# A change to a kernel

A Trainium2 kernel in raw Bass. Each change is traced through the code before it is run; then its result is given, and at the end why.

## The inputs

From the reference program:

~~~python
D_MODEL = 1024
BATCH = 1
SEQ = 512
DEPTH = 2
N_A_LAYERS = max(1, DEPTH // 2)
N_B_LAYERS = DEPTH - N_A_LAYERS
DIFF_HEADS = 8
DIFF_QK_DIM = 64
DIFF_V_DIM = 2 * DIFF_QK_DIM
T5_BUCKETS = 32
T5_MAX_DISTANCE = 128
MLA_HEADS = 16
MLA_QK_NOPE = 128
MLA_QK_ROPE = 64
MLA_V_DIM = 128
MLA_Q_LORA = 512
MLA_KV_LORA = 256
ROPE_BASE = 10000.0
D_FF = 2816
CONV_WIDTH = 3
PLE_DIM = 256
Q_BLOCK = 128
RMS_EPS = 1e-6
NEG_INF = -1e30
POS_OFFSET_MAX = 1024
DEPTH_2 = 1
HEAD_DIM = 64
NSA_HEADS = 8
NSA_KV_HEADS = 2
NSA_GROUP = NSA_HEADS // NSA_KV_HEADS
CMP_BLOCK = 32
CMP_STRIDE = 16
CMP_HIDDEN = 256
SLC_BLOCK = 64
N_SELECT = 16
WINDOW = 512
NSA_Q_BLOCK = 64
N_BRANCH = 3
CONV_CHANNELS = 256
CONV_WIDTH_2 = 31
GLA_HEADS = 4
GLA_KEY_DIM = 128
GLA_VALUE_DIM = 256
GLA_GATE_RANK = 16
GLA_TAU = 16.0
GLA_CHUNK = 64
REL_BUCKETS = 32
REL_MAX_DIST = 128
D_FF_2 = -(-8 * D_MODEL // (3 * 256)) * 256
EPS = 1e-6
NEG = -1e30
BIG = 1e30
D_IN = sum(IN_SPLITS)
def setup_inputs(seed=0):
    out = dict(first_inputs(seed))
    for name, value in second_inputs(seed + 1).items():
        if name != "x":
            out[name + "_2"] = value
    return out
def setup_inputs(seed=0):
    import zlib
    import numpy as np
    out = dict(_drawn_inputs(seed))
    spreads = {}
    factors = {'a_lam_k1': 8.0,
     'a_lam_q2': 8.0,
     'kv_norm': 4.376,
     'ckv_norm': 4.806,
     'k_nope_norm': 8.0,
     'k_pe_norm': 8.0,
     'b_cq_norm': 8.0,
     'b_q_nope_norm': 8.0,
     'b_q_pe_norm': 8.0,
     'ffn_conv_b': 3.396,
     'ple_norm': 5.78,
     'mix_norm_g_2': 2.68,
     'cmp_pos_k_2': 8.0,
     'cmp_w1_k_2': 3.303,
     'cmp_b1_k_2': 64.0,
     'cmp_w2_k_2': 3.269,
     'cmp_pos_v_2': 15.627,
     'cmp_b1_v_2': 64.0,
     'conv_b_2': 23.45,
     'conv_ln_g_2': 22.548,
     'conv_ln_b_2': 64.0,
     'gla_b_alpha_2': 8.0,
     'gla_norm_g_2': 7.083,
     'ple_norm_g_2': 200.0,
     'ffn_norm_g_2': 8.0,
     'p_2': 3.754,
     'ple_w_gate_2': 5.343,
     'ple_w_proj_2': 3.758}
    for name, (base, spread) in spreads.items():
        noise = np.random.default_rng([zlib.crc32(name.encode()), seed]).standard_normal(out[name].shape)
        drawn = base * np.exp(spread * noise) if base else spread * noise
        out[name] = jnp.asarray(drawn.astype(out[name].dtype))
    for name, factor in factors.items():
        out[name] = (out[name] * factor).astype(out[name].dtype)
    return out
~~~

## The kernel

This version passes the check below. Parts that the changes do not touch are left out, as marked.

~~~python
import math
from collections import namedtuple
from contextlib import ExitStack
import concourse.bass as bass
import numpy as np
from concourse import mybir
P = 128
S = 512
D = 1024
DC = D // P
NQ = S // P
FF = 2816
# ... lines 13 to 18 left out
BH, NOPE, ROPE = 16, 128, 64
QL, KVL = 512, 256
ROPE_BASE = 10000.0
CH, CKV, CD = 8, 2, 64
CMPB, CMPS, HID = 32, 16, 256
NCMP = S // CMPS - CMPB // CMPS + 1
# ... lines 25 to 28 left out
LEN = [(i + 1) * P for i in range(NQ)]
OFF = [sum(LEN[:i]) for i in range(NQ)]
CAUSAL = sum(LEN)
# ... lines 32 to 73 left out
c_turned c_tcopied c_pv c_otaken gl_alpha gl_abs gl_exp gl_ln gl_la gl_scale gl_scan gl_exps
# ... lines 75 to 78 left out
VEC_COLS = [("attn0", DC), ("attn1", DC), ("kv", DC), ("ffn0", DC), ("ffn1", DC), ("ple0", DC), ("ple1", DC),
# ... lines 80 to 93 left out
BAND = CH * 2 * S
# ... lines 95 to 98 left out
def wait(eng, sem, value):
    if not (isinstance(value, int) and value <= 0):
        eng.wait_ge(sem, value)
# ... lines 102 to 116 left out
def build_program(nc, a, out):
    with ExitStack() as ctx:
# ... lines 119 to 126 left out
        def sem(name):
            return ctx.enter_context(nc.semaphore(name))
        lin = ctx.enter_context(nc.psum_tensor("lin", [P, 2, 512], F32))
        scores = ctx.enter_context(nc.psum_tensor("scores", [P, 2, 512], F32))
        stat = ctx.enter_context(nc.psum_tensor("stat", [P, 512], F32))
        turn = ctx.enter_context(nc.psum_tensor("turn", [P, 2, 512], F32))
        obank = ctx.enter_context(nc.psum_tensor("obank", [P, 512], F32))
        h = sb("h", P, DC, S)
        g, g_hi = sb("g", P, DC, S, rounded="g_hi")
        low, g_lo = sb("low", P, DC, S, rounded="g_lo")
# ... lines 137 to 191 left out
        den = small[:, 32:48]
        f_hi = area_r("f_hi", 0, FC, S)
        f_lo = area_r("f_lo", FC * S, FC, S)
        f_u = area(2 * FC * S, 4, S + 2)
        f_c = area(2 * FC * S + 4 * (S + 2), 4, S)
        f_sg = area(2 * FC * S + 4 * (S + 2) + 4 * S, 2, S)
        p_gp = area(4096, 2, S)
        p_sg = area(4096 + 2 * S, 2, S)
        p_t = area(4096 + 4 * S, 2, S)
        p_hi = area_r("p_hi", 4096 + 6 * S, 2, S)
        p_lo = area_r("p_lo", 4096 + 8 * S, 2, S)
        at = DC * S
        b_g2_hi = area_r("b_g2_hi", at, DC, S); b_o = area(0, BH, S); at += DC * S
        b_o_hi = area_r("b_o_hi", at, BH, S); b_o_lo = area_r("b_o_lo", at + BH * S, BH, S)
        b_sc = g[:, :, :].rearrange("p (x i) s -> p x i s", x=2)
        b_cr = area(at, 7, S); b_raw = b_cr; at += 7 * S
        b_sq = b_ri = area(at, 5, S); at += 5 * S
        b_ckv_hi = area_r("b_ckv_hi", at, 2, S); at += 2 * S
        b_cq_hi = area_r("b_cq_hi", at, 4, S); at += 4 * S
        b_kp = area(at, S); at += S
        b_dsq = area(at, 7, S)
        b_qn = area(at, 2, 2, S); at += 4 * S
        b_kn = area(at, 2, 2, S); at += 4 * S
        b_qp = area(at, 2, S); at += 2 * S
        b_rt = area(at, 3, S); at += 3 * S
        b_g2_lo = area_r("b_g2_lo", at, DC, S)
        b_ckv_lo = area_r("b_ckv_lo", at, 2, S); at += 2 * S
        b_cq_lo = area_r("b_cq_lo", at, 4, S); at += 4 * S
        b_v = low[:, 0:4, :].rearrange("p (a b) s -> p a b s", a=2)
        b_pt = low[:, 4:8, :]
        at = 0
        c_sc = area(at, NQ, 2, S); c_gl = at; at += 8 * S
        c_z = area(at, 23, S); at += 23 * S
        c_ct = c_z[:, 8:16, :]
        c_hp = area(at, 2, S + CW - 1); at += 2 * (S + CW - 1)
        c_acc = area(at, 2, S); at += 2 * S
# ... lines 228 to 233 stand in the diff
        c_ga = area(at, NQ, 24); at += NQ * 24
        c_kc = area(at, 32); at += 32
        c_vc = area(at, 2, CD); at += 2 * CD
        c_hid = area(at, 4, 2 * NCMP); at += 4 * 2 * NCMP
        c_cs = area(at, CH, NQ, NCMP); at += CH * NQ * NCMP
        c_cden = area(at, CH * NQ); at += CH * NQ
        c_cmin = area(at, CH * NQ); at += CH * NQ
        c_small_end = at
        at = c_gl
        gl_qt = area(at, S); at += S
        gl_kt = area(at, S); at += S
        gl_kd = area(at, S); at += S
        gl_b = area(at, S); at += S
        gl_t = area(at, 2, S); at += 2 * S
        gl_s = area(at, 2, S); at += 2 * S
        at = DC * S + 23 * S + 2 * (S + CW - 1) + 2 * S
        gl_am = area(at, GH, NCH // 2, GCH); at += GH * NCH // 2 * GCH
        gl_kdt = area(at, NQ, P); at += S
        gl_vt = area(at, NQ, 2 * P); at += 2 * S
        gl_us = area(at, NCH, GV); at += NCH * GV
        gl_st = area(at, NCH, GV); at += NCH * GV
        gl_bds = area(at, NCH, 2 * P); at += NCH * 2 * P
        gl_o = area(at, 2, S); at += 2 * S
        gl_e = area(at, 3, S); at += 3 * S
        gl_reset = area(at, S); at += S
        gl_dn = small[:, 48:48 + NCH]
        w2c = sb("w2c", P, 4, CD)
        walpha = sb("walpha", P, P)
        landed = [sem("weights_landed_in_slot0"), sem("weights_landed_in_slot1")]
        q = Signals(*(sem(name) for name in SIGNALS))
        ab_dram = nc.dram_tensor("a_bias_by_distance", [P + 1, BAND], F32, kind="Internal").ap()
        g_dram = nc.dram_tensor("bias_by_distance", [P + 1, BAND], F32, kind="Internal").ap()
        block = ctx.enter_context(nc.Block())
        def end_stage(eng, n):
            eng.drain().then_inc(q.stage_end, 1)
            eng.wait_ge(q.stage_end, 3 * (n - 1))
# ... lines 270 to 284 left out
        def _(sp):
# ... lines 286 to 301 left out
            def a_bias_by_distance():
                bias_by_distance(0, ab_dram, a_grow, a_neg,
                                 [(a_bias[:, :, OFF[i]:OFF[i] + LEN[i]], S - LEN[i]) for i in range(NQ)])
            def c_bias_by_distance():
                bias_by_distance(1, g_dram, c_bias, neg, [(c_bias, 0)])
            for name, count, blocks, per in STREAM:
                src = a["w_" + name]
                def load(k, n, i, end):
                    wait(sp, q.weights_split, n - 1 + 2 * i if n >= 2 else 0)
# ... lines 311 to 315 left out
        def _(pe):
# ... lines 317 to 327 left out
            def tile(t, parity, w, first, rhs):
                wait(pe, q.tile_taken, t - 1)
                for k, (x_hi, x_lo) in enumerate(rhs):
                    hi, lo = (p_[:, (first + k) * P:(first + k + 1) * P] for p_ in w)
                    pe.matmul(lin[:, parity, :], hi, x_hi, start=k == 0, stop=False)
                    pe.matmul(lin[:, parity, :], hi, x_lo, start=False, stop=False)
                    mm = pe.matmul(lin[:, parity, :], lo, x_hi, start=False, stop=k == len(rhs) - 1)
# ... lines 335 to 372 left out
            def turn_weights(src, i, dst_bank):
                for j in range(i + 1):
                    mm = pe.transpose(dst_bank[:, j * P:(j + 1) * P], src[:, j * P:(j + 1) * P], ident)
                return mm
            pe.wait_ge(q.table_in, 48)
            for hd in range(AH):
                b = (scores[:, 0, :], scores[:, 1, :], turn[:, 0, :], turn[:, 1, :])[hd % 4]
# ... lines 380 to 385 left out
            def a_step(s, par, proj, attn, tail):
# ... lines 387 to 390 left out
                def score(k):
                    if attn:
# ... lines 393 to 395 left out
                        wait(pe, q.a_biased, 4 * hd + k)
                        for c in range(2):
                            rows = slice(64 * c, 64 * c + 64)
                            mm = pe.matmul(scores[:, c, 0:LEN[i]], a_qk[rows, 1 - par, 0, i * P:(i + 1) * P],
                                           a_qk[rows, 1 - par, 1, 0:LEN[i]], start=True, stop=True)
                        mm.then_inc(q.a_scored, 1)
                def sums(j):
                    if proj:
                        pe.wait_ge(q.a_squared, 2 * s + j + 1)
                        wait(pe, q.a_logged, 2 * s + j)
                        if j == 0:
                            wait(pe, q.a_ologged, s - 1 if tail else 0)
# ... lines 408 to 422 left out
                if proj:
                    pe.wait_ge(q.tile_taken, TILE["a_qkv"] + 3 * s + 3)
                    wait(pe, q.a_otaken, s - 1)
                    for j in range(NQ):
                        mm = pe.transpose(obank[:, j * P:(j + 1) * P], a_raw[:, 2, j * P:(j + 1) * P], ident)
                    mm.then_inc(q.a_vturned, 1)
                if attn:
                    hd = s - 1
                    for k in range(NQ):
                        i = NQ - 1 - k
                        pe.wait_ge(q.a_weights, 4 * hd + k + 1)
                        wait(pe, q.a_tcopied, 4 * hd + k - 1)
                        turn_weights(a_sc[:, i, 0, :], i, turn[:, k % 2, :]).then_inc(q.a_turned, 1)
                    pe.wait_ge(q.a_vcopied, s + 1 if proj else AH)
                    pe.wait_ge(q.a_tcopied, 4 * hd + 4)
                    for j in range(NQ):
                        mm = pe.matmul(obank[:, j * P:S], a_v[:, 1 - par, j, :], a_pt[:, j, j * P:S],
# ... lines 440 to 455 left out
            for n, (tiles, m) in enumerate((((0, 1), ones), ((2,), ones64), ((3, 4, 5, 6), ones))):
                pe.wait_ge(q.bd_squared, tiles[-1] + 1)
                wait(pe, q.bd_logged, n)
# ... lines 459 to 462 left out
            pe.matmul(obank[:, :], rot, b_rt[:, 0, :], start=True, stop=True).then_inc(q.bd_rotated, 1)
            end_stage(pe, 5)
            def b_step(s, par, proj, attn):
# ... lines 466 to 472 left out
                def score(x, i):
                    if attn:
# ... lines 475 to 478 left out
                        wait(pe, q.b_biased, n - 1)
                        qb = slice(i * P, (i + 1) * P)
                        rows = slice(64 * x, 64 * x + 64)
                        pe.matmul(scores[:, i % 2, 0:LEN[i]], b_qn[:, 1 - par, x, qb], b_kn[:, 1 - par, x, 0:LEN[i]],
                                  start=True, stop=False)
                        pe.matmul(scores[:, i % 2, 0:LEN[i]], b_qp[rows, 1 - par, qb], b_kp[rows, 0:LEN[i]],
                                  start=False, stop=True).then_inc(q.b_scored, 1)
                def sums(j):
                    if proj:
                        pe.wait_ge(q.b_squared, 5 * s + j + 1)
                        wait(pe, q.b_logged, 5 * s + j)
# ... lines 490 to 494 left out
                if proj:
                    pe.wait_ge(q.b_normed, 5 * s + 3)
                    wait(pe, q.b_otaken, 2 * s - 2)
                    wait(pe, q.b_vcopied, 2 * s)
                    pe.matmul(obank[:, :], rot, b_rt[:, 0, :], start=True, stop=True).then_inc(q.b_rotated, 1)
                score(1, 3)
                if proj:
                    for x in range(2):
# ... lines 503 to 507 left out
                        for j in range(NQ):
                            mm = pe.transpose(obank[:, j * P:(j + 1) * P], b_raw[:, 5 + x, j * P:(j + 1) * P], ident)
                        mm.then_inc(q.b_vturned, 1)
                if attn:
                    for x in range(2):
                        n = 8 * (s - 1) + 4 * x
                        for i in range(NQ):
                            pe.wait_ge(q.b_weights, n + i + 1)
                            wait(pe, q.b_tcopied, n + i - 1)
                            turn_weights(b_sc[:, x, i, :], i, turn[:, i % 2, :]).then_inc(q.b_turned, 1)
                        pe.wait_ge(q.b_tcopied, n + 4)
                        if x == 0:
                            pe.wait_ge(q.b_vcopied, 2 * s + 2 if proj else 2 * B_PAIRS)
                            wait(pe, q.b_otaken, 2 * s - 2)
                        else:
                            pe.wait_ge(q.b_otaken, 2 * s - 1)
                        for j in range(NQ):
                            mm = pe.matmul(obank[:, j * P:S], b_v[:, 1 - par, x, j * P:(j + 1) * P], b_pt[:, j, j * P:S],
# ... lines 526 to 536 left out
            for hd in range(CH):
                b = (scores[:, 0, :], scores[:, 1, :], turn[:, 0, :], turn[:, 1, :])[hd % 4]
# ... lines 539 to 545 left out
            for k in range(8):
# ... lines 547 to 550 left out
                for c in range(8):
                    for x in range(2):
                        mm = pe.matmul(lin[:, t % 2, 0:2 * NCMP], w[x][:, c * P:(c + 1) * P].bitcast(F32),
                                       c_zp[:, k // 4, 8 * (k % 2) + c, :], start=c == 0 and x == 0,
                                       stop=c == 7 and x == 1)
                mm.then_inc(q.tile_done, 1)
            for k in range(NQ):
                mm = pe.transpose(stat[:, k * P:(k + 1) * P], c_z[:, 22, k * P:(k + 1) * P], ident)
            mm.then_inc(q.gates_turned, 1)
            for x in range(2):
                for j in range(NQ):
                    mm = pe.transpose(turn[:, x, j * P:(j + 1) * P], c_z[:, 6 + x, j * P:(j + 1) * P], ident)
                mm.then_inc(q.c_vturned, 1)
            pe.wait_ge(q.hid_act, 4)
            for x in range(2):
                for c in range(2):
                    mm = pe.matmul(obank[64 * x:64 * x + 64, 0:NCMP], w2c[:, c, :],
                                   c_hid[:, c, x * NCMP:(x + 1) * NCMP], start=c == 0, stop=c == 1)
            mm.then_inc(q.kc_made, 1)
            pe.wait_ge(q.kc_copied, 1)
            for x in range(2):
                for c in range(2):
                    mm = pe.matmul(obank[0:NCMP, x * CD:(x + 1) * CD], c_hid[:, 2 + c, x * NCMP:(x + 1) * NCMP],
                                   w2c[:, 2 + c, :], start=c == 0, stop=c == 1)
            mm.then_inc(q.kc_made, 1)
            pe.wait_ge(q.kc_copied, 3)
            for kv in range(2):
                for t in range(4):
                    for i in range(NQ):
                        hd = 4 * kv + t
                        at_ = (t * NQ + i) * NCMP
                        mm = pe.matmul(scores[:, kv, at_:at_ + NCMP], c_z[64 * kv:64 * kv + 64, t, i * P:(i + 1) * P],
                                       c_kc[64 * kv:64 * kv + 64, 0:NCMP], start=True, stop=True)
                mm.then_inc(q.cc_scored, 1)
            for hd in range(CH):
                pe.wait_ge(q.cc_scaled, 1)
                pe.wait_ge(q.c_vcopied, 2)
                wait(pe, q.cc_copied, hd - 1)
                for i in range(NQ):
# ... lines 590 to 606 stand in the diff
                    if s < CH:
                        rows = slice(64 * (s // 4), 64 * (s // 4) + 64)
                        wait(pe, q.c_biased, 4 * s + k)
                        for x in range(2):
# ... lines 611 to 624 stand in the diff
            for hd in range(GH):
                rows = slice(GK * hd, GK * hd + GK)
                b = (scores[:, 0, :], scores[:, 1, :], turn[:, 0, :], turn[:, 1, :])[hd]
                for n in range(NCH):
                    ch = slice(n * GCH, (n + 1) * GCH)
                    mm = pe.matmul(b[64 * (n % 2):64 * (n % 2) + 64, (n // 2) * GCH:(n // 2 + 1) * GCH],
                                   gl_kt[rows, ch], gl_qt[rows, ch], start=True, stop=True)
                mm.then_inc(q.gl_att, 1)
            for j in range(NQ):
                mm = pe.transpose(obank[:, j * P:(j + 1) * P], gl_kd[:, j * P:(j + 1) * P], ident)
            mm.then_inc(q.gl_kdt, 1)
            for x in range(2):
                for j in range(NQ):
                    mm = pe.transpose(lin[:, x, j * P:(j + 1) * P], c_z[:, 18 + x, j * P:(j + 1) * P], ident)
                mm.then_inc(q.gl_kdt, 1)
            pe.wait_ge(q.gl_kdc, 3)
            pe.wait_ge(q.gl_attc, 4)
            for n in range(NCH):
                rows = slice(64 * (n % 2), 64 * (n % 2) + 64)
                b = (scores[:, 0, :], scores[:, 1, :])[n % 2]
                if n >= 2:
                    pe.wait_ge(q.gl_uc, 4 * (n - 1))
                mm = pe.matmul(b[:, 0:2 * P], gl_kdt[rows, n // 2, :], gl_vt[rows, n // 2, :], start=True, stop=True)
                mm.then_inc(q.gl_u, 1)
            pe.wait_ge(q.gl_mask, 2)
            for x in range(2):
                for odd in range(2):
                    rows = slice(64 * odd, 64 * odd + 64)
                    b = (lin[:, 0, :], lin[:, 1, :], turn[:, 0, :], turn[:, 1, :])[2 * x + odd]
                    for y in range(2):
                        for n2 in range(NCH // 2):
                            mm = pe.matmul(b[64 * y:64 * y + 64, n2 * GCH:(n2 + 1) * GCH],
                                           gl_vt[rows, n2, (2 * x + y) * GV:(2 * x + y + 1) * GV],
                                           gl_am[rows, 2 * x + y, n2, :], start=True, stop=True)
                    mm.then_inc(q.gl_out, 1)
            pe.wait_ge(q.gl_bd, 4)
            for x in range(2):
                b = (stat, obank)[x]
# ... lines 663 to 666 left out
            for x in range(2):
                pe.wait_ge(q.gl_sq, x + 1)
                pe.wait_ge(q.gl_sum, 2)
                wait(pe, q.gl_log, x)
# ... lines 671 to 677 left out
            for x in range(2):
                mm = pe.matmul(obank[:, :], ones, gl_s[:, x, :], start=x == 0, stop=x == 1)
# ... lines 680 to 691 left out
        def _(ve):
# ... lines 693 to 704 left out
            def residual(name):
                t = TILE[name]
                if name in ("ffn0_out", "ffn1_out", "ffn2_out", "b_wo"):
                    with ve.Fori(0, DC) as i:
                        for u in range(2):
                            ve.wait_ge(q.tile_done, 2 * i + t + u + 1)
                            wait(ve, q.tile_taken, 2 * i + t + u)
                            ve.tensor_tensor(h[:, i, :], lin[:, (t + u) % 2, :], h[:, i, :], ALU.add)\
                                .then_inc(q.tile_taken, 1)
                    return
                with ve.Fori(0, DC // 2) as i:
                    for u in range(2):
                        ve.wait_ge(q.tile_done, 2 * i + t + u + 1)
                        ve.tensor_tensor(h[:, 2 * i + u, :], lin[:, (t + u) % 2, :], h[:, 2 * i + u, :], ALU.add)\
                            .then_inc(q.tile_taken, 1)
            def take(t, par, dst):
                ve.wait_ge(q.tile_done, t + 1)
                ve.tensor_tensor(dst, lin[:, par, :], r[:, :], ALU.mult).then_inc(q.tile_taken, 1)
            def bias_of_any_positions():
# ... lines 724 to 728 left out
                for i in range(NQ):
                    ve.tensor_scalar(a_dist[:, OFF[i]:OFF[i] + LEN[i]], posf[:, 0:LEN[i]], -1.0, posq[:, i:i + 1],
                                     ALU.mult, ALU.add).then_inc(q.bias_built, 1)
                    for hd in range(AH):
                        ve.tensor_scalar(a_bias[:, hd, OFF[i]:OFF[i] + LEN[i]], maskt[:, S - LEN[i]:S],
# ... lines 734 to 752 left out
            def conv_ffn(n):
# ... lines 754 to 756 left out
                def pair(i, u):
                    for j in range(2):
                        k = 2 * u + j
                        ve.wait_ge(q.tile_done, t0 + k + 1 + 4 * i)
                        wait(ve, q.f_first, f0 + 4 * i + k - 3)
                        ve.tensor_tensor(f_u[:, k, 2:S + 2], lin[:, (t0 + k) % 2, :], r[:, :], ALU.mult)\
# ... lines 763 to 783 left out
            def ple(n):
# ... lines 785 to 791 left out
                def one(i, j):
                    b = j % 2
                    ve.wait_ge(q.tile_done, t0 + 2 * j + 1 + 8 * i)
                    ve.tensor_tensor(p_gp[:, b, :], lin[:, (t0 + 2 * j) % 2, :], r[:, :], ALU.mult)\
# ... lines 796 to 798 left out
                    ve.tensor_tensor(p_t[:, b, :], lin[:, (t0 + 2 * j + 1) % 2, :], p_sg[:, b, :], ALU.mult)\
# ... lines 800 to 813 left out
            for hd in range(AH):
                ve.wait_ge(q.g_made, hd + 1)
                b = (scores[:, 0, :], scores[:, 1, :], turn[:, 0, :], turn[:, 1, :])[hd % 4]
# ... lines 817 to 855 left out
            def a_step(s, par, proj, attn, tail):
# ... lines 857 to 860 left out
                def biased(k):
                    if attn:
                        n, i = 4 * hd + k, NQ - 1 - k
                        ve.wait_ge(q.a_scored, n + 1)
                        wait(ve, q.a_turned, n - 3)
                        bias = a_bias[:, hd, OFF[i]:OFF[i] + LEN[i]] if isinstance(hd, int) else \
                            a_bias[:, bass.ds(hd, 1), OFF[i]:OFF[i] + LEN[i]].rearrange("p a l -> p (a l)")
                        ve.scalar_tensor_tensor(out=a_sc[:, i, :, 0:LEN[i]], in0=scores[:, :, 0:LEN[i]],
                                                scalar=-(AQK ** -0.5),
                                                in1=bias.unsqueeze(1).broadcast_to([P, 2, LEN[i]]),
                                                op0=ALU.mult, op1=ALU.subtract).then_inc(q.a_biased, 1)
                        ve.wait_ge(q.a_biased, n + 1)
                        ve.tensor_reduce(nmax[:, 2 * i:2 * i + 2], a_sc[:, i, :, 0:LEN[i]], AX.X, ALU.min)\
                            .then_inc(q.a_min, 1)
                def weights_(k):
                    if attn:
# ... lines 877 to 882 left out
                        ve.tensor_scalar(a_sc[:, i, 0, 0:LEN[i]], a_sc[:, i, 0, 0:LEN[i]], d[:, 0:1], None, ALU.mult)\
# ... lines 884 to 886 left out
                        ve.scalar_tensor_tensor(out=a_sc[:, i, 0, 0:LEN[i]], in0=a_sc[:, i, 1, 0:LEN[i]],
                                                scalar=d[:, 1:2], in1=a_sc[:, i, 0, 0:LEN[i]], op0=ALU.mult,
# ... lines 889 to 912 left out
                if attn:
                    ve.wait_ge(q.a_pv, s)
                    ve.tensor_copy(a_rawo, obank[:, :]).then_inc(q.a_otaken, 1)
# ... lines 916 to 923 left out
            gains("kv", b_g2_hi, b_g2_lo, q.h_gained2)
# ... lines 925 to 945 left out
            ve.tensor_tensor(b_rt[:, 1, :], obank[:, :], sinb[:, :], ALU.mult).then_inc(q.bd_terms, 1)
# ... lines 947 to 950 left out
            def b_step(s, par, proj, attn):
                def take_(j):
                    if proj:
                        ve.wait_ge(q.tile_done, TILE["b_pair"] + 7 * s + j + 1)
                        ve.tensor_copy(b_raw[:, j, :], lin[:, (TILE["b_pair"] + 7 * par + j) % 2, :])\
                            .then_inc(q.tile_taken, 1)
                def biased(x, i):
                    if attn:
                        n = 8 * (s - 1) + 4 * x + i
                        ve.wait_ge(q.b_scored, n + 1)
                        wait(ve, q.b_turned, n - 7)
                        ve.scalar_tensor_tensor(out=b_sc[:, x, i, 0:LEN[i]], in0=scores[:, i % 2, 0:LEN[i]],
                                                scalar=-((NOPE + ROPE) ** -0.5), in1=maskt[:, S - LEN[i]:S],
                                                op0=ALU.mult, op1=ALU.subtract).then_inc(q.b_biased, 1)
                        ve.wait_ge(q.b_biased, n + 1)
                        ve.tensor_reduce(nmax[:, 4 * x + i:4 * x + i + 1], b_sc[:, x, i, 0:LEN[i]], AX.X, ALU.min)\
                            .then_inc(q.b_min, 1)
                def weights_(x, i):
                    if attn:
# ... lines 970 to 974 left out
                        ve.tensor_scalar(b_sc[:, x, i, 0:LEN[i]], b_sc[:, x, i, 0:LEN[i]], d, None, ALU.mult)\
# ... lines 976 to 988 left out
                if proj:
                    ve.wait_ge(q.b_rotated, s + 1)
                    ve.tensor_tensor(b_rt[:, 1, :], obank[:, :], sinb[:, :], ALU.mult).then_inc(q.b_terms, 1)
# ... lines 992 to 995 left out
                if attn:
                    for x in range(2):
                        ve.wait_ge(q.b_pv, 2 * s - 1 + x)
                        ve.tensor_copy(b_o[:, 2 * (s - 1) + x, :], obank[:, :]).then_inc(q.b_otaken, 1)
# ... lines 1000 to 1009 left out
            for hd in range(CH):
                ve.wait_ge(q.g_made, AH + hd + 1)
                b = (scores[:, 0, :], scores[:, 1, :], turn[:, 0, :], turn[:, 1, :])[hd % 4]
# ... lines 1013 to 1015 left out
            def c_take(j, jj):
                ve.wait_ge(q.tile_done, t0 + j + 1)
                ve.tensor_tensor(c_z[:, j, :], lin[:, (t0 + jj) % 2, :], r[:, :], ALU.mult).then_inc(q.tile_taken, 1)
# ... lines 1019 to 1028 left out
            for k in range(4):
                z = c_z[:, 8 + k, :].rearrange("p (n l) -> p l n", l=CMPS)
                for half in range(2):
                    rows = slice(64 * half, 64 * half + 64)
                    for over in range(2):
                        pos = vec[rows, VEC["cmp_pos"] + 16 * (k // 2) + 8 * over:VEC["cmp_pos"] + 16 * (k // 2) + 8 * over + 8]
                        ins = ve.tensor_tensor(c_zp[rows, k // 2, 8 * over:8 * over + 8, (k % 2) * NCMP:(k % 2 + 1) * NCMP],
                                               z[rows, half::2, over:over + NCMP],
                                               pos.unsqueeze(2).broadcast_to([64, 8, NCMP]), ALU.add)
                        ins.then_inc(q.zp_made, 1)
            for k in range(4):
                t = TILE["c_cmp"] + 2 * k
                ve.wait_ge(q.tile_done, t + 1)
                ve.tensor_copy(c_hid[:, k, :], lin[:, t % 2, 0:2 * NCMP]).then_inc(q.tile_taken, 1)
                ve.wait_ge(q.tile_done, t + 2)
                ve.wait_ge(q.tile_taken, t + 1)
                ve.tensor_tensor(c_hid[:, k, :], lin[:, (t + 1) % 2, 0:2 * NCMP], c_hid[:, k, :], ALU.add)\
# ... lines 1046 to 1049 left out
            for i in range(NQ):
                n = min(NCMP, 7 + 8 * i)
# ... lines 1052 to 1055 left out
            ve.tensor_copy(c_kc[:, 0:NCMP], obank[:, 0:NCMP]).then_inc(q.kc_copied, 1)
            ve.wait_ge(q.kc_made, 2)
            for x in range(2):
                ve.tensor_copy(c_vc[0:NCMP, x, :], obank[0:NCMP, x * CD:(x + 1) * CD]).then_inc(q.kc_copied, 1)
            for kv in range(2):
                ve.wait_ge(q.cc_scored, kv + 1)
                ve.scalar_tensor_tensor(
                    out=c_cs[:, 4 * kv:4 * kv + 4, :, :].rearrange("p h i n -> p (h i n)"), in0=scores[:, kv, 0:4 * NQ * NCMP],
                    scalar=-(CD ** -0.5), in1=c_cb[:, 4 * kv:4 * kv + 4, :, :].rearrange("p h i n -> p (h i n)"),
                    op0=ALU.mult, op1=ALU.subtract).then_inc(q.cc_biased, 1)
            ve.wait_ge(q.cc_biased, 2)
            cs3 = c_cs[:, :, :, :].rearrange("p h i n -> p (h i) n")
            ve.tensor_reduce(c_cmin, cs3, AX.X, ALU.min).then_inc(q.cc_reduced, 1)
            ve.wait_ge(q.cc_reduced, 1)
            ve.tensor_tensor(cs3, cs3, c_cmin.unsqueeze(2).broadcast_to([P, CH * NQ, NCMP]), ALU.subtract)\
                .then_inc(q.cc_reduced, 1)
            ve.wait_ge(q.cc_exped, 1)
            ve.tensor_reduce(c_cden, cs3, AX.X, ALU.add).then_inc(q.cc_reduced, 1)
            ve.wait_ge(q.cc_reduced, 3)
            ve.reciprocal(c_cden, c_cden).then_inc(q.cc_recip, 1)
            ve.wait_ge(q.cc_recip, 1)
            ve.wait_ge(q.gates_made, 1)
            d3 = c_cden.rearrange("p (h i) -> p h i", i=NQ)
            ve.tensor_tensor(d3, d3, c_ga[:, :, :].rearrange("p i (h b) -> p h i b", b=3)[:, :, :, 0], ALU.mult)\
                .then_inc(q.cc_recip, 1)
            ve.wait_ge(q.cc_recip, 2)
            ve.tensor_scalar(d3[:, :, 0], d3[:, :, 0], v1("first_block"), None, ALU.mult).then_inc(q.cc_recip, 1)
            ve.wait_ge(q.cc_recip, 3)
            ve.tensor_tensor(cs3, cs3, c_cden.unsqueeze(2).broadcast_to([P, CH * NQ, NCMP]), ALU.mult)\
                .then_inc(q.cc_scaled, 1)
            end_stage(ve, 10)
            def conv_tap(k):
                x, j = k % 2, k // 2
                if j == 0:
                    ve.wait_ge(q.c_glu, 3)
                    ve.tensor_scalar(c_acc[:, x, :], c_hp[:, x, 0:S], v1("dw", CW * x), v1("dw_b", x), ALU.mult,
                                     ALU.add).then_inc(q.conv_step, 1)
                elif j < CW:
# ... lines 1094 to 1099 stand in the diff
                ve.wait_ge(q.c_exped, 2 * n + 2)
                ve.reciprocal(d, d).then_inc(q.c_recip, 1)
                ve.wait_ge(q.c_recip, n + 1)
                ve.tensor_tensor(d, d, c_ga[:, i, 3 * s + 1:3 * s + 3], ALU.mult).then_inc(q.c_gated, 1)
                ve.wait_ge(q.c_gated, n + 1)
                for x in range(2):
# ... lines 1106 to 1111 stand in the diff
                    wait(ve, q.c_turned, 2 * n - 6)
                    ve.scalar_tensor_tensor(out=c_sc[:, i, :, 0:LEN[i]], in0=scores[:, :, 0:LEN[i]], scalar=-(CD ** -0.5),
                                            in1=c_bias[:, s:s + 1, S - LEN[i]:S].broadcast_to([P, 2, LEN[i]]),
                                            op0=ALU.mult, op1=ALU.subtract).then_inc(q.c_biased, 1)
                    ve.wait_ge(q.c_biased, n + 1)
                    ve.tensor_reduce(nmax[:, 2 * i:2 * i + 2], c_sc[:, i, :, 0:LEN[i]], AX.X, ALU.min).then_inc(q.c_min, 1)
                    if n:
# ... lines 1119 to 1130 stand in the diff
            ve.memset(gl_reset.rearrange("p (n c) -> p n c", c=GCH)[:, :, 0:1], 0.0).then_inc(q.gl_scale, 1)
            ve.memset(gl_bds[:, :, :], 0.0).then_inc(q.gl_scale, 1)
            ve.wait_ge(q.gl_ln, 1)
            ve.scalar_tensor_tensor(out=gl_b, in0=gl_e[:, 1, :], scalar=0.0, in1=gl_e[:, 0, :], op0=ALU.min,
                                    op1=ALU.subtract).then_inc(q.gl_la, 1)
            ve.wait_ge(q.gl_la, 1)
            ve.tensor_scalar(gl_e[:, 0, :], gl_b, 1.0 / TAU, None, ALU.mult).then_inc(q.gl_la, 1)
            ve.wait_ge(q.gl_la, 2)
            ve.wait_ge(q.gl_scale, 3)
            ve.tensor_tensor_scan(gl_b, gl_reset, gl_e[:, 0, :], 0.0, ALU.mult, ALU.add).then_inc(q.gl_scan, 1)
            ve.wait_ge(q.gl_scan, 1)
            b3 = gl_b.rearrange("p (n c) -> p n c", c=GCH)
            ve.tensor_tensor(gl_e[:, 0, :].rearrange("p (n c) -> p n c", c=GCH), b3[:, :, GCH - 1:GCH].broadcast_to([P, NCH, GCH]),
                             b3, ALU.subtract).then_inc(q.gl_scan, 1)
            ve.wait_ge(q.gl_exps, 4)
            ve.scalar_tensor_tensor(out=gl_qt, in0=c_z[:, 16, :], scalar=GK ** -0.5, in1=gl_t[:, 0, :], op0=ALU.mult,
                                    op1=ALU.mult).then_inc(q.gl_prod, 1)
            ve.tensor_tensor(gl_kt, c_z[:, 17, :], gl_t[:, 1, :], ALU.mult).then_inc(q.gl_prod, 1)
            ve.tensor_tensor(gl_kd, c_z[:, 17, :], gl_e[:, 1, :], ALU.mult).then_inc(q.gl_prod, 1)
            for hd in range(GH):
                b = (scores[:, 0, :], scores[:, 1, :], turn[:, 0, :], turn[:, 1, :])[hd]
                ve.wait_ge(q.gl_att, hd + 1)
                ve.tensor_copy(gl_am[:, hd, :, :].rearrange("p n c -> p (n c)"), b[:, 0:NCH // 2 * GCH])\
                    .then_inc(q.gl_attc, 1)
            ve.wait_ge(q.gl_kdt, 1)
            ve.tensor_copy(gl_kdt[:, :, :].rearrange("p j c -> p (j c)"), obank[:, :]).then_inc(q.gl_kdc, 1)
            for x in range(2):
                ve.wait_ge(q.gl_kdt, 2 + x)
                ve.tensor_copy(gl_vt[:, :, x * P:(x + 1) * P], lin[:, x, :].rearrange("p (j c) -> p j c", c=P))\
                    .then_inc(q.gl_kdc, 1)
            for n in range(NCH):
                b = (scores[:, 0, :], scores[:, 1, :])[n % 2]
                ve.wait_ge(q.gl_u, n + 1)
                for hd in range(GH):
                    rows = slice(GK * hd, GK * hd + GK)
                    ve.tensor_copy(gl_us[rows, n, :], b[rows, hd * GV:(hd + 1) * GV]).then_inc(q.gl_uc, 1)
            ve.wait_ge(q.gl_uc, 4 * NCH)
# ... lines 1168 to 1176 left out
            for x in range(2):
                ve.wait_ge(q.gl_out, 5 + x)
                ve.tensor_copy(gl_o[:, x, :], (stat, obank)[x][:, :]).then_inc(q.gl_sum, 1)
            for x in range(2):
                for odd in range(2):
                    b = (lin[:, 0, :], lin[:, 1, :], turn[:, 0, :], turn[:, 1, :])[2 * x + odd]
# ... lines 1183 to 1186 left out
            for x in range(2):
# ... lines 1188 to 1192 left out
                ve.tensor_tensor(low[:, 6 + x, :], gl_t[:, x, :], c_z[:, 20 + x, :], ALU.mult)
# ... lines 1194 to 1202 left out
            out_lows(DC + BH, low, g_hi, g_lo, range(DC))
# ... lines 1204 to 1208 left out
            def gated(i, u):
                ve.wait_ge(q.tile_done, t0 + 2 * u + 1 + 4 * i)
                ve.tensor_tensor(f_c[:, 2 * u, :], lin[:, (t0 + 2 * u) % 2, :], r[:, :], ALU.mult)\
                    .then_inc(q.tile_taken, 1)
                ve.wait_ge(q.tile_done, t0 + 2 * u + 2 + 4 * i)
                ve.tensor_tensor(f_c[:, 2 * u + 1, :], lin[:, (t0 + 2 * u + 1) % 2, :], r[:, :], ALU.mult)\
# ... lines 1215 to 1230 left out
        def _(ac):
            def rounded(vname, c, hi):
                ac.activation(hi[:, c, :], h[:, c, :], ACT.Copy, scale=v1(vname, c)).then_inc(q.h_rounded, 1)
            def out_highs(src, hi, chunks):
                for k in chunks:
                    ac.activation(hi[:, k, :], src[:, k, :], ACT.Copy).then_inc(q.out_rounded, 1)
# ... lines 1237 to 1251 left out
            def conv_ffn(n):
                factor(f"ffn{n}")
                t0, f0 = TILE[f"ffn{n}_in"], 2 * FC * n
                def pair(i, u):
                    for j in range(2):
# ... lines 1257 to 1259 left out
                        wait(ac, q.f_through, FC * n + 2 * i + u - 1)
# ... lines 1261 to 1295 left out
            def a_step(s, par, proj, attn, tail):
# ... lines 1297 to 1301 left out
                def exps(k):
                    if attn:
                        n, i = 4 * hd + k, NQ - 1 - k
                        ac.wait_ge(q.a_min, n + 1)
                        for x in range(2):
                            e = a_sc[:, i, x, 0:LEN[i]]
# ... lines 1308 to 1325 left out
                if proj:
                    ac.wait_ge(q.a_vturned, s + 1)
                    ac.activation(a_v[:, par, :, :].rearrange("p j c -> p (j c)"), obank[:, :], ACT.Copy)\
                        .then_inc(q.a_vcopied, 1)
                if attn:
                    for k in range(NQ):
                        i = NQ - 1 - k
                        ac.wait_ge(q.a_turned, 4 * hd + k + 1)
                        ac.activation(a_pt[:, 0:i + 1, i * P:(i + 1) * P],
                                      turn[:, k % 2, 0:LEN[i]].rearrange("p (j c) -> p j c", c=P), ACT.Copy)\
# ... lines 1336 to 1346 left out
            for c in range(DC):
                rounded("kv", c, b_g2_hi)
# ... lines 1349 to 1355 left out
            def b_step(s, par, proj, attn):
# ... lines 1357 to 1360 left out
                def exps(x, i):
                    if attn:
                        n = 8 * (s - 1) + 4 * x + i
                        ac.wait_ge(q.b_min, n + 1)
                        e = b_sc[:, x, i, 0:LEN[i]]
# ... lines 1366 to 1374 left out
                if proj:
                    for x in range(2):
                        ac.wait_ge(q.b_vturned, 2 * s + x + 1)
                        ac.activation(b_v[:, par, x, :], obank[:, :], ACT.Copy).then_inc(q.b_vcopied, 1)
                if attn:
                    for x in range(2):
                        for i in range(NQ):
# ... lines 1382 to 1384 left out
                            ac.activation(b_pt[:, 0:i + 1, i * P:(i + 1) * P],
                                          turn[:, i % 2, 0:LEN[i]].rearrange("p (j c) -> p j c", c=P), ACT.Copy)\
# ... lines 1387 to 1398 left out
            load_p(2)
            factor("mix2")
            for x in range(2):
                ac.wait_ge(q.tile_taken, TILE["c_in"] + 15 + x)
                ac.activation(c_acc[:, x, :], c_z[:, 14 + x, :], ACT.Sigmoid).then_inc(q.c_sigmoid, 1)
            for x in range(2):
                ac.wait_ge(q.tile_taken, TILE["c_in"] + 21 + x)
                ac.activation(c_z[:, 20 + x, :], c_z[:, 20 + x, :], ACT.Silu).then_inc(q.gl_silu, 1)
            end_stage(ac, 9)
            ac.wait_ge(q.gates_turned, 1)
            ac.activation(c_ga[:, :, :], stat[:, :].rearrange("p (i c) -> p i c", c=P)[:, :, 0:24], ACT.Sigmoid)\
                .then_inc(q.gates_made, 1)
            for x in range(2):
                ac.wait_ge(q.c_vturned, x + 1)
                ac.activation(c_v[:, x, :, :].rearrange("p j c -> p (j c)"), turn[:, x, :], ACT.Copy)\
                    .then_inc(q.c_vcopied, 1)
            for k in range(4):
                ac.wait_ge(q.tile_taken, TILE["c_cmp"] + 2 * k + 2)
                ac.activation(c_hid[:, k, :], c_hid[:, k, :], ACT.Silu, bias=v1("cmp_b1", k)).then_inc(q.hid_act, 1)
            ac.wait_ge(q.cc_reduced, 2)
            cs3 = c_cs[:, :, :, :].rearrange("p h i n -> p (h i) n")
            ac.activation(cs3, cs3, ACT.Exp, scale=-1.0).then_inc(q.cc_exped, 1)
            for hd in range(CH):
                ac.wait_ge(q.cc_turned, hd + 1)
                ac.activation(c_ct[0:NCMP, hd, :], turn[0:NCMP, hd % 2, :], ACT.Copy).then_inc(q.cc_copied, 1)
            end_stage(ac, 10)
            for s in range(CH + 1):
                for k in range(NQ):
                    i = NQ - 1 - k
                    if s < CH:
                        n = 4 * s + k
                        ac.wait_ge(q.c_min, n + 1)
                        for x in range(2):
                            e = c_sc[:, i, x, 0:LEN[i]]
                            ac.activation(e, e, ACT.Exp, bias=nmax[:, 2 * i + x:2 * i + x + 1], scale=-1.0,
                                          accum_out=den[:, 2 * i + x:2 * i + x + 1]).then_inc(q.c_exped, 1)
                    if s > 0:
# ... lines 1436 to 1444 stand in the diff
            ac.activation(gl_e[:, 1, :], stat[:, :], ACT.Identity, bias=v1("b_alpha")).then_inc(q.gl_abs, 1)
            ac.wait_ge(q.gl_abs, 1)
            ac.activation(gl_e[:, 0, :], gl_e[:, 1, :], ACT.Abs).then_inc(q.gl_abs, 1)
            ac.wait_ge(q.gl_abs, 2)
            ac.activation(gl_e[:, 0, :], gl_e[:, 0, :], ACT.Exp, scale=-1.0).then_inc(q.gl_exp, 1)
            ac.wait_ge(q.gl_exp, 1)
            ac.activation(gl_e[:, 0, :], gl_e[:, 0, :], ACT.Ln, bias=ones[:, 0:1]).then_inc(q.gl_ln, 1)
            ac.wait_ge(q.gl_scan, 1)
            ac.activation(gl_t[:, 0, :], gl_b, ACT.Exp).then_inc(q.gl_exps, 1)
            ac.activation(gl_t[:, 1, :], gl_b, ACT.Exp, scale=-1.0).then_inc(q.gl_exps, 1)
            ac.activation(gl_dn, gl_b.rearrange("p (n c) -> p n c", c=GCH)[:, :, GCH - 1], ACT.Exp).then_inc(q.gl_exps, 1)
            ac.wait_ge(q.gl_scan, 2)
            ac.activation(gl_e[:, 1, :], gl_e[:, 0, :], ACT.Exp).then_inc(q.gl_exps, 1)
            for x in range(2):
                ac.wait_ge(q.gl_add, 2 * x + 2)
                ac.activation(gl_s[:, x, :], gl_o[:, x, :], ACT.Square).then_inc(q.gl_sq, 1)
            for x in range(2):
                inv_sqrt(gl_e[:, x, :], GV, q.gl_ss, q.gl_log, q.gl_fac, x + 1, x + 1)
            for x in range(2):
                ac.wait_ge(q.ln_cent, x + 1)
                ac.activation(gl_s[:, x, :], c_acc[:, x, :], ACT.Square).then_inc(q.ln_sq, 1)
            ac.wait_ge(q.ln_summed, 2)
            ac.activation(gl_e[:, 2, :], obank[:, :], ACT.Ln, bias=eps[:, 0:1], scale=1.0 / CC).then_inc(q.ln_logged, 1)
            ac.wait_ge(q.ln_logged, 1)
            ac.activation(gl_e[:, 2, :], gl_e[:, 2, :], ACT.Exp, scale=-0.5).then_inc(q.ln_logged, 1)
            for x in range(2):
                ac.wait_ge(q.ln_norm, x + 1)
                ac.activation(low[:, 4 + x, :], gl_o[:, x, :], ACT.Silu, bias=v1("ln_b", x))
            end_stage(ac, 12)
            out_highs(low, g_hi, range(DC))
            end_stage(ac, 13)
            factor("ffn2")
            t0 = TILE["ffn2_in"]
            def gate(i, u):
                ac.wait_ge(q.tile_taken, t0 + 2 * u + 1 + 4 * i)
                wait(ac, q.f_through, 2 * FC + 2 * i + u - 1)
                ac.activation(f_sg[:, u, :], f_c[:, 2 * u, :], ACT.Silu).then_inc(q.s_gate, 1)
# ... lines 1482 to 1492 left out
        def _(po):
# ... lines 1494 to 1501 left out
            for name, count, blocks, per in STREAM:
                def split(k, n, i, end):
                    at_ = slice(0, blocks[k % 2] * P)
                    po.wait_ge(landed[n % 2], 16 * (n // 2 + 1) + 16 * i)
                    wait(po, q.tile_done, end)
# ... lines 1507 to 1522 left out
def _consts():
    i = np.arange(P)
    rot = np.zeros((P, P), np.float32)
    low = i % ROPE < ROPE // 2
    rot[i[low] + ROPE // 2, i[low]] = -1.0
    rot[i[~low] - ROPE // 2, i[~low]] = 1.0
# ... lines 1529 to 1536 left out
def _lay_out(x):
# ... lines 1538 to 1549 left out
    a["cmp_w2"] = np.concatenate([f["cmp_w2_k_2"][0].reshape(2, P, CD), f["cmp_w2_v_2"][0].reshape(2, P, CD)])\
# ... lines 1551 to 1572 left out
    for n in range(B_PAIRS):
        up = np.concatenate([uq[:, n, 0, :NOPE], uq[:, n, 1, :NOPE], uq[:, n, 0, NOPE:], uq[:, n, 1, NOPE:]], axis=1)
        kv = np.concatenate([ukv[:, n, 0, :NOPE], ukv[:, n, 1, :NOPE], ukv[:, n, 0, NOPE:], ukv[:, n, 1, NOPE:]], axis=1)
        pair += [_side_by_side(_blocks(up)), np.pad(_side_by_side(_blocks(kv)), ((0, 0), (0, 4 * P)))]
# ... lines 1577 to 1581 left out
    heads = [nq[:, CD * i:CD * (i + 1)] for i in range(CH)]
    cols = [c for t in range(4) for c in (heads[t], heads[t + 4])] + [ks, kw, vs, vw]
    for m in (kc, vc):
        for x in range(CKV):
            cols += [m[:, CD * x:CD * (x + 1)]] * 2
# ... lines 1587 to 1598 left out
    vecs = {
        "attn0": _columns(f["attn_norm"][0]), "attn1": _columns(f["attn_norm"][1]), "kv": _columns(f["kv_norm"]),
# ... lines 1601 to 1632 left out
~~~

## The check

Each version is built for the chip and then run in the instruction-level simulator with its race detector on. The run must end, and the outputs must be finite and agree with the reference within bounds. A version can fail by a data race, a semaphore race, a deadlock, NaN or inf, wrong values, a read of memory that it has not written, or a refusal by the build. The simulator fills memory that was never written with NaN and refuses most reads of bytes that still belong to an earlier tile. The race detector takes semaphore waits and drains, with what follows from them, as order. Queue order serves between TensorE's matmuls and transposes, except in the row-tile case below; on another engine it does not order a compute instruction's write after an earlier compute instruction's read, whatever the distance. It also counts as data races, when nothing orders them, two engines on one PSUM bank and 32-partition quadrant, reads included; two matmuls from different row tiles of one tiling mode into one bank and quadrant; and two Pool instructions in which different Q7 cores both read or both write the same 16 partitions, the cores being counted from each operand's start partition. A wait on an engine's compute instruction covers its earlier compute instructions. Most reads of SBUF or PSUM bytes last written under another tensor's name are refused, padding included.

## Change 1, to the kernel above

~~~diff
--- before.py
+++ after.py
@@ -228,6 +228,8 @@
         c_bias = area(at, CH, S); at += CH * S
         c_cb = area(at, CH, NQ, NCMP); at += CH * NQ * NCMP
         c_pt = area(at, 2, NQ, S); c_zp = area(at, 2, 16, 2 * NCMP)
+        c_pts = (c_pt, g[:, :, :].rearrange("p (x j) s -> p x j s", x=2))
+        turns = (turn, lin)
         neg = area(at + 4 * S, P); onehot = area(at + 6 * S, S)[0:BUCKETS, :]
         relt = area(at + 7 * S, CH)[0:BUCKETS, :]; at += 8 * S
         c_v = area(at, 2, NQ, P); at += 2 * S
@@ -590,17 +592,18 @@
                     mm = pe.transpose(turn[0:NCMP, hd % 2, i * P:(i + 1) * P], c_cs[:, hd, i, :], ident)
                 mm.then_inc(q.cc_turned, 1)
             end_stage(pe, 10)
-            def c_out_product(hd):
+            def c_out_product(hd, j):
                 out_rows = slice(64 * (hd % 2), 64 * (hd % 2) + 64)
                 kv = hd // 4
-                pe.wait_ge(q.c_tcopied, 8 * hd + 8)
-                wait(pe, q.c_otaken, hd // 2)
-                for j in range(NQ):
-                    for x in range(2):
-                        pe.matmul(obank[out_rows, j * P:S], c_v[:, x, j, kv * CD:(kv + 1) * CD],
-                                  c_pt[:, x, j, j * P:S], start=j == 0 and x == 0, stop=False)
-                pe.matmul(obank[out_rows, :], c_vc[0:NCMP, kv, :], c_ct[0:NCMP, hd, :],
-                          start=False, stop=True).then_inc(q.c_pv, 1)
+                if j == 0:
+                    pe.wait_ge(q.c_tcopied, 8 * hd + 8)
+                    wait(pe, q.c_otaken, hd // 2)
+                for x in range(2):
+                    pe.matmul(obank[out_rows, j * P:S], c_v[:, x, j, kv * CD:(kv + 1) * CD],
+                              c_pts[hd % 2][:, x, j, j * P:S], start=j == 0 and x == 0, stop=False)
+                if j == NQ - 1:
+                    pe.matmul(obank[out_rows, :], c_vc[0:NCMP, kv, :], c_ct[0:NCMP, hd, :],
+                              start=False, stop=True).then_inc(q.c_pv, 1)
             for s in range(CH + 2):
                 for k in range(NQ):
                     i = NQ - 1 - k
@@ -611,14 +614,14 @@
                             mm = pe.matmul(scores[:, x, 0:LEN[i]], c_z[rows, s % 4, i * P:(i + 1) * P],
                                            c_z[rows, 4 + x, 0:LEN[i]], start=True, stop=True)
                         mm.then_inc(q.c_scored, 1)
-                    if s > 1 and k == 0:
-                        c_out_product(s - 2)
+                    if s > 1:
+                        c_out_product(s - 2, k)
                     if 0 < s <= CH:
                         n = 4 * (s - 1) + k
                         pe.wait_ge(q.c_weights, 2 * n + 2)
                         for x in range(2):
-                            wait(pe, q.c_tcopied, 2 * n - 1 + x)
-                            turn_weights(c_sc[:, i, x, :], i, turn[:, x, :]).then_inc(q.c_turned, 1)
+                            wait(pe, q.c_tcopied, 2 * n - 3 + x)
+                            turn_weights(c_sc[:, i, x, :], i, turns[n % 2][:, x, :]).then_inc(q.c_turned, 1)
             end_stage(pe, 11)
             pe.matmul(stat[:, :], walpha[32:48, :], c_z[32:48, 22, :], start=True, stop=True).then_inc(q.gl_alpha, 1)
             pe.wait_ge(q.gl_prod, 3)
@@ -1094,6 +1097,9 @@
                     ve.wait_ge(q.conv_step, k - 1)
                     ve.scalar_tensor_tensor(out=c_acc[:, x, :], in0=c_hp[:, x, j:j + S], scalar=v1("dw", CW * x + j),
                                             in1=c_acc[:, x, :], op0=ALU.mult, op1=ALU.add).then_inc(q.conv_step, 1)
+            def c_output(pair_):
+                ve.wait_ge(q.c_pv, 2 * pair_ + 2)
+                ve.tensor_copy(low[:, pair_, :], obank[:, :]).then_inc(q.c_otaken, 1)
             def weights_(n):
                 s, i = n // 4, NQ - 1 - n % 4
                 d = den[:, 2 * i:2 * i + 2]
@@ -1106,6 +1112,8 @@
                     ve.tensor_scalar(c_sc[:, i, x, 0:LEN[i]], c_sc[:, i, x, 0:LEN[i]], d[:, x:x + 1], None,
                                      ALU.mult).then_inc(q.c_weights, 1)
             for s in range(CH):
+                if s in (4, 6):
+                    c_output((s - 4) // 2)
                 for k in range(NQ):
                     n, i = 4 * s + k, NQ - 1 - k
                     ve.wait_ge(q.c_scored, n + 1)
@@ -1119,12 +1127,9 @@
                         weights_(n - 1)
                     for j in range(2):
                         conv_tap(2 * n + j)
-                if s % 2 and s >= 3:
-                    ve.wait_ge(q.c_pv, s - 1)
-                    ve.tensor_copy(low[:, (s - 3) // 2, :], obank[:, :]).then_inc(q.c_otaken, 1)
             weights_(4 * CH - 1)
-            ve.wait_ge(q.c_pv, CH)
-            ve.tensor_copy(low[:, 3, :], obank[:, :]).then_inc(q.c_otaken, 1)
+            for pair_ in (2, 3):
+                c_output(pair_)
             end_stage(ve, 11)
             ve.memset(gl_reset, 1.0).then_inc(q.gl_scale, 1)
             ve.wait_ge(q.gl_scale, 1)
@@ -1436,9 +1441,9 @@
                         for x in range(2):
                             ac.wait_ge(q.c_turned, 8 * (s - 1) + 2 * k + x + 1)
                             if k == 0 and x == 0:
-                                wait(ac, q.c_pv, s - 1)
-                            ac.activation(c_pt[:, x, 0:i + 1, i * P:(i + 1) * P],
-                                          turn[:, x, 0:LEN[i]].rearrange("p (j c) -> p j c", c=P), ACT.Copy)\
+                                wait(ac, q.c_pv, s - 2)
+                            ac.activation(c_pts[(s - 1) % 2][:, x, 0:i + 1, i * P:(i + 1) * P],
+                                          turns[k % 2][:, x, 0:LEN[i]].rearrange("p (j c) -> p j c", c=P), ACT.Copy)\
                                 .then_inc(q.c_tcopied, 1)
             end_stage(ac, 11)
             ac.wait_ge(q.gl_alpha, 1)
~~~

### Trace

1. Diff hunks in order.
 - Names: `c_pts` pairs `c_pt` with a `[P,2,4,512]` view of `g`; `turns` pairs `turn` with `lin`, two banks each.
 - TensorE product: `c_out_product(hd, j)` is split in four, with operand `c_pts[hd % 2]`; it touches `obank`, `c_tcopied`, `c_otaken` and `c_pv`.
 - TensorE loop: the product runs at each `k`; transposes go to `turns[n % 2]`, waiting on `c_tcopied` at `2n-3+x` instead of `2n-1+x`.
 - VectorE: `c_output(pair_)` copies `obank` to `low`, at the start of s=4 and s=6 and twice after the loop; the old copies at the ends of s=3, 5, 7 go.
 - ScalarE: copies from `turns[k % 2]` into `c_pts[(s-1) % 2]`, waiting on `c_pv` at s-2 instead of s-1.

2. Shapes and legality. `g` is `sb("g", P, DC, S)`, so DC=8 splits as x=2, j=4. `b_sc` uses the same style of split on `g`. Slice `[:, x, j, j*P:S]` steps dim 0 by one row and stays inside the row. `lin` is `[P,2,512]` F32 like `turn`, so `lin[:, x, 0:LEN[i]]` fits one bank. TensorE writes it and ScalarE reads it, both permitted on PSUM. No new SBUF is allocated.

3. Does the index agree between writer and reader of the transposes? TensorE uses n=4(s-1)+k, hence n%2 = k%2, which ScalarE uses. For the products, head s-1 is copied into `c_pts[(s-1)%2]` and read as `c_pts[hd%2]` with hd=s-1. The parities match.

4. Is a transpose bank overwritten before its copy? The last user of the same banks is n-2. Its copy x is copy number 2(n-2)+x+1 = 2n-3+x, exactly the value waited for. For n=0 the values are -3 and -2, for n=1 -1 and 0, all skipped by `wait`. For n=2: 1 and 2, the copies of n=0. For n=31: 59 and 60, the copies of n=29. The increment sits on each ScalarE copy, so the count means completion.

5. Who used `lin` before n=1? The `c_cmp` matmuls, emptied by VectorE's `tensor_copy` and `tensor_tensor` with `tile_taken`, before `end_stage(ve, 10)`. The drain and `stage_end` wait order this before stage 11. `turn` was last read by ScalarE's `c_ct` copies, before `end_stage(ac, 10)`. Afterwards, `gl_kdt` transposes write `lin` after `end_stage(pe, 11)`, and ScalarE's copies precede its own `end_stage(ac, 11)`. The PSUM bank question closes; VectorE in stage 11 reads only `scores` and `obank`.

6. Is `c_pts` overwritten while being read? At ScalarE step s, head s-1 goes into the buffer whose previous reader was head s-3. `c_pv` reaches s-2 when head s-3's final matmul ends, and a wait on that covers its earlier matmuls. s=3: waits for 1, head 0 done. s=8: waits for 6, head 5 done. s=1 and s=2 skip, being first writes.

7. What held these bytes before? `c_pt` lies over `c_zp`, last read by TensorE in stage 10. `g` shares bytes with `g_hi`, the rounded input. The stage-9 projections' end is left out, but `end_stage(pe, 10)` follows all `c_cmp` tiles on the TensorE queue, so those reads are past. No printed stage-11 line other than the change's own touches `g_hi` or `g`; the Pool lines are partly and lines 137-191 wholly unprinted and prove nothing either way.

8. Name rule: does any read of `g` meet bytes last written as `g_hi`? For chunk j the product reads columns j*P to S. Copies for i=3,2,1,0 write chunks 0..i at columns of block i, so chunk j has every block i≥j written under `g`. Chunk 3, columns 384..511, comes from i=3; nothing else of chunk 3 is read. In stage 13 `out_highs(low, g_hi, range(DC))` rewrites all of `g_hi` before its use.

9. Does the split product keep its accumulation? `start` is set only at j=0, x=0, and the last matmul has `stop=True`. Between pieces TensorE writes `scores`, `turn` and `lin`, never `obank`. The PSUM page of the Trainium skill confines what `first_mm` clears to one bank and the quadrants written. Even heads use rows 0-63, odd heads 64-127, and heads run one after another. j=0 covers all 512 columns, later pieces add to columns from j*P. The sum is unchanged. The 31-row `c_vc` matmul uses a smaller tile than the K=128 ones, so it is a different tiling mode, in the order it already had.

10. Is the wait at j==0 sufficient for j=1..3? `c_tcopied >= 8*hd+8` is all copies of that head, on the same queue ahead of the later pieces, and step 6 stops overwriting until `c_pv`.

11. `obank` handover. Heads 2 and 3 need `c_otaken` 1, from `c_output(0)`, which waits `c_pv` 2, both of heads 0 and 1. Heads 4 and 5 need 2, with `c_output(1)` at `c_pv` 4; heads 6 and 7 need 3, with `c_output(2)` at 6. The last copy waits 8, before `end_stage(ve, 11)`. Each copy sees a whole pair and TensorE cannot start the next before it.

12. Can the new positions deadlock? At VectorE s=4 start, n=15 is biased. Head 1's product ends at TensorE step 3, k=3, which needs only `c_biased` 15 for its score, and earlier copies. So `c_pv` 2 comes. TensorE step 4 then blocks at head 2 for `c_otaken` 1, which VectorE gives before asking for score 16. s=6 is alike: head 3 ends in step 5, k=3. At step 8 TensorE wants `c_otaken` 3; VectorE needs `weights_(31)`, hence `c_exped` 64, from ScalarE step 7. That step's copies are of head 6, transposed in TensorE step 7, already issued. `c_pv` 6 is head 5, step 7. It proceeds. Step 9 waits `c_tcopied` 64, from ScalarE step 8, whose `c_pv` 6 is met.

13. Middle cycle check, s=5, k=2. TensorE turns n=18 after `c_tcopied` 33, copy of n=16, made in ScalarE step 5, k=0, after the exponentials of n=20 at `c_min` 21. VectorE n=20 needs `c_turned` 34, n=16's transposes at TensorE step 5, k=0. That precedes k=2. `c_out_product(3,0)` in between waits `c_tcopied` 32, ScalarE step 4's last copy, needing `c_min` 20 and n=15's transposes from step 4. No cycle.

14. Moved neighbours on VectorE: `c_output` writes `low`, untouched by the conv taps and weights around it; `den`, `nmax` and `c_sc` keep their waits, `c_turned` at 2n-6 still naming n-4. `c_pv`, `c_tcopied`, `c_otaken` and `c_turned` each have a single incrementing engine in the printed lines, so the semaphore question closes too.

15. Weighing: no fault is met. The riskiest new access is ScalarE's write into `g` and its reuse two heads later, closed by `wait(ac, q.c_pv, s - 2)`; the residue is the unprinted aliasing of `g`. The forecast is that the version passes.

Verdict before the run: it passes the check (chance of passing: 90 in 100).

### Result

The version passed the check.

## Why change 1 passed

A near version deadlocked:

~~~text
DeadlockException: Deadlock detected!
simulate(): machine quiescent with 28 timeline(s) still parked — deadlock:
  core 0 I-10028: parked on SemWait { wait: SyncWait { sync_type: semaphore, id: 118, ant_name: Some("weights_split"), wait_mode: sem_ge_reg, wait_value: None, wait_reg: Some("SP_tmp_538") }, receive_overhead_ns: 0 }
  core 0 I-3656: parked on SemWait { wait: SyncWait { sync_type: semaphore, id: 223, ant_name: Some("c_otaken"), wait_mode: sem_ge_imm, wait_value: Some(1), wait_reg: None }, receive_overhead_ns: 29 }
[cut]
~~~

From that version to this one:

~~~diff
--- before.py
+++ after.py
@@ -1113,4 +1113,6 @@
                                      ALU.mult).then_inc(q.c_weights, 1)
             for s in range(CH):
+                if s in (4, 6):
+                    c_output((s - 4) // 2)
                 for k in range(NQ):
                     n, i = 4 * s + k, NQ - 1 - k
@@ -1124,6 +1126,4 @@
                     if n:
                         weights_(n - 1)
-                    if k == 0 and s in (4, 6):
-                        c_output((s - 4) // 2)
                     for j in range(2):
                         conv_tap(2 * n + j)
~~~

The place most easily broken is the `obank` handover. At s=4, k=0 TensorE issues the score, then `c_out_product(2, 0)`, which waits on `c_otaken` at 2 // 2 = 1, then the transposes of n = 12. VectorE's work for n = 16 has `wait(ve, q.c_turned, 2 * n - 6)`, which is 26. Two increments per n make 26 the end of n = 12's transposes, which stand behind that product.

`c_output(0)` must therefore precede that wait on VectorE. The line that secures it is `if s in (4, 6):` before the `k` loop. `c_output(0)` itself needs only `c_pv` 2, reached at TensorE step 3.

The near version called it at `if k == 0 and s in (4, 6):`, after the `c_turned` wait and `weights_`. VectorE would wait for n = 12's transposes, TensorE for `c_otaken`. Its message shows I-3656 parked on `c_otaken` at `wait_value: Some(1)`, which is that product's wait. The list is cut, so the VectorE half, `c_turned` at 26, is likely rather than named. The `weights_split` wait is likely a consequence.

The rule comes from the code: each queue issues in order and blocks at an unmet wait. The message confirms the `c_otaken` half.

The trace in hindsight. Step 12 decided it: `c_otaken` 1 comes "before asking for score 16". It left out the sharper link, `c_turned` 26 (n = 12's transposes behind the product), and step 15 ranked the write into `g` as riskier.

Step 13 has one slip: "`c_out_product(3,0)` in between". At step 5, k=0, that product is issued before n=16's transposes; those between them and k=2's transposes are pieces 1 and 2. Its values 32, 33 and 34 recount correctly, and its conclusion stands.

Step 5 rests partly on left-out stage numbering behind `3 * (n - 1)`. Steps 7 and 8 rest on the unprinted `sb` helper and lines 137-191. The pass settles in the simulator the doubt over `g` and `g_hi`; it settles nothing about the chip.

To carry over. When a consumer's release (here `c_otaken`) is moved within an engine's queue, list every wait ahead of it and check that none needs work queued on the other engine behind the instruction awaiting that release.
